# A change to a kernel

A Trainium2 kernel in raw Bass. Each change is traced through the code before it is run; then its result is given, and at the end why.

## The inputs

From the reference program:

~~~python
D_MODEL = 1024
BATCH = 1
SEQ = 512
DEPTH = 2
DEC_BATCH = 1
DEC_SEQ = 2048
PAST_LEN = 128
H_A = 6
HEAD_A = 64
A_W = H_A * HEAD_A
LORA_W = 64
LORA_A = 64
DECAY_SCALE = math.exp(-0.5)
H_B = 6
D_NOPE = 64
D_ROPE = 32
D_QK = D_NOPE + D_ROPE
D_V = 64
B_W = H_B * D_V
Q_RANK = 192
KV_RANK = 128
ROPE_THETA = 10000.0
Q_BLOCK = 128
C_GROUPS = 4
C_W = 256
C_GW = C_W // C_GROUPS
CHUNK = 128
D_MIX = A_W + B_W + C_W
CONV_W = 3
A_CONV_COLS = 3 * A_W + 2 * LORA_W + 2 * LORA_A
IN_COLS = A_CONV_COLS + A_W + Q_RANK + KV_RANK + D_ROPE + B_W + 3 * C_W
NORM_EPS = 1e-6
GN_EPS = 64e-5
kernel_name = "hybrid_rwkv7_mla_gmlp_encoder"
_drawn_inputs = setup_inputs
def setup_inputs(seed: int = 0) -> dict:
    key = jax.random.key(seed)
    ks = jax.random.split(key, 32)
    n = lambda i, shape: jax.random.normal(ks[i], shape, jnp.float32)
    D = D_MODEL
    conv_base = jnp.array([0.25, 1.0, 0.25], jnp.float32)[None, :, None]
    return {
        'x_prompt': n(0, (BATCH, SEQ, D)),
        'x_sample': n(1, (DEC_BATCH, DEC_SEQ, D)),
        'c_prompt': n(2, (BATCH, D)),
        'c_sample': n(3, (DEC_BATCH, D)),
        'norm_w': 1.0 + 0.02 * n(4, (DEPTH, D)),
        'ada_w': n(5, (DEPTH, D, 3 * D)) * (0.5 * D ** -0.5),
        'ada_b': 0.1 * n(6, (DEPTH, 3 * D)),
        'w_in': n(7, (DEPTH, D, IN_COLS)) * D ** -0.5,
        'conv_a': conv_base + 0.1 * n(8, (DEPTH, CONV_W, A_CONV_COLS)),
        'decay_w0': 0.5 * n(9, (DEPTH, 2, A_W)),
        'decay_up': n(10, (DEPTH, 2, LORA_W, A_W)) * (0.5 * LORA_W ** -0.5),
        'iclr_a0': 0.5 * n(11, (DEPTH, 2, A_W)),
        'iclr_up': n(12, (DEPTH, 2, LORA_A, A_W)) * (0.5 * LORA_A ** -0.5),
        'k_k': 0.85 + 0.05 * n(13, (DEPTH, A_W)),
        'k_a': 1.0 + 0.05 * n(14, (DEPTH, A_W)),
        'r_k': 0.1 * n(15, (DEPTH, H_A, HEAD_A)),
        'gn_w': 1.0 + 0.02 * n(16, (DEPTH, A_W)),
        'gn_b': 0.02 * n(17, (DEPTH, A_W)),
        'q_norm_w': 1.0 + 0.02 * n(18, (DEPTH, Q_RANK)),
        'w_uq': n(19, (DEPTH, Q_RANK, H_B * D_QK)) * Q_RANK ** -0.5,
        'kv_norm_w': 1.0 + 0.02 * n(20, (DEPTH, KV_RANK)),
        'w_ukv': n(21, (DEPTH, KV_RANK, H_B * (D_NOPE + D_V))) * KV_RANK ** -0.5,
        'qk_q_norm_w': 1.0 + 0.02 * n(22, (DEPTH, D_QK)),
        'qk_k_norm_w': 1.0 + 0.02 * n(23, (DEPTH, D_QK)),
        'sgu_ln_w': 1.0 + 0.02 * n(24, (DEPTH, C_W)),
        'sgu_ln_b': 0.02 * n(25, (DEPTH, C_W)),
        'w_s': n(26, (DEPTH, C_GROUPS, CHUNK, CHUNK)) * (0.5 * CHUNK ** -0.5),
        'b_s': 1.0 + 0.1 * n(27, (DEPTH, C_GROUPS, CHUNK)),
        'w_out': n(28, (DEPTH, D_MIX, D)) * D_MIX ** -0.5,
    }
def setup_inputs(seed=0):
    import zlib
    import numpy as np
    out = dict(_drawn_inputs(seed))
    spreads = {}
    factors = {'norm_w': 3.784,
     'decay_up': 3.206,
     'k_k': 200.0,
     'k_a': 3.819,
     'gn_w': 187.608,
     'gn_b': 190.743,
     'q_norm_w': 26.461,
     'w_uq': 3.477,
     'kv_norm_w': 29.683,
     'qk_q_norm_w': 29.965,
     'qk_k_norm_w': 27.729,
     'sgu_ln_w': 52.528,
     'sgu_ln_b': 48.112,
     'b_s': 12.842}
    for name, (base, spread) in spreads.items():
        noise = np.random.default_rng([zlib.crc32(name.encode()), seed]).standard_normal(out[name].shape)
        drawn = base * np.exp(spread * noise) if base else spread * noise
        out[name] = __import__('jax').numpy.asarray(drawn.astype(out[name].dtype))
    for name, factor in factors.items():
        out[name] = (out[name] * factor).astype(out[name].dtype)
    return out
~~~

## The kernel

This version passes the check below. Parts that the changes do not touch are left out, as marked.

~~~python
import itertools
import math
from contextlib import ExitStack, contextmanager
import numpy as np
import concourse.bass as bass
from concourse import mybir
F32 = mybir.dt.float32
ALU = mybir.AluOpType
ACT = mybir.ActivationFunctionType
AX = mybir.AxisListType
P = 128
D = 1024
KD = D // P
T0, T1 = 512, 2048
T = T0 + T1
G = 512
NG = T // G
TPG = G // P
NT = T // P
LAYERS = 2
HA, DH = 6, 64
BA = HA * DH // P
CH = 64
NCONV = 11
# ... lines 25 to 27 left out
HB, DQK, DN, DR, DV = 6, 96, 64, 32, 64
# ... lines 29 to 31 left out
SUB = 32
C_NORM, C_CONV, C_W0, C_A0, C_KK, C_KA, C_RK, C_GNW, C_GNB, C_QN, C_KVN, C_BS, C_QKW, C_ADAB, C_ALL = np.cumsum(
    [0, 8, 33, 6, 6, 3, 3, 3, 3, 3, 2, 1, 4, 2, 16]).tolist()
R_ADAB, R_QKW, R_LNW, R_LNB, R_ALL = np.cumsum([0, 3 * D, 2 * DQK, CW, CW]).tolist()
K_ID, K_BD, K_MA, K_KX, K_LV, K_RST, K_HS, K_HT, K_ALL = np.cumsum(
# ... lines 37 to 39 left out
        self.order, self.at, self.n, self.banks, self.base = [], {}, {"act": 0, "dve": 0}, banks, base
    def add(self, label, engine):
        self.n[engine] += 1
        self.at[label] = len(self.order)
# ... lines 44 to 55 left out
def stage(nc, names):
    with ExitStack() as ctx:
        sems = [ctx.enter_context(nc.semaphore(f"{n}_{next(STAGES)}")) for n in names.split()]
        with nc.Block() as block:
            yield (block, *sems)
        for s in sems:
            nc.sync.sem_clear(s)
        nc.all_engine_barrier()
# ... lines 64 to 72 left out
def build(nc, d):
    ctx = ExitStack()
    with ctx:
        def sb(name, shape, c=ctx):
            return c.enter_context(nc.sbuf_tensor(name, shape, F32))
        ps = ctx.enter_context(nc.psum_tensor("ps", [P, 8, 512], F32))
        kc = sb("kc", [P, K_ALL])
        cols = [sb(f"col{l}", [P, C_ALL]) for l in range(LAYERS)]
        sg = sb("sg", [P, KD, 2])
        amod = sb("amod", [P, 2, 2, KD])
        eps = sb("eps", [P, 4])
        ident = kc[:, K_ID:K_ID + P]
        sems = [dict(nc=nc, d=d, ps=ps, kc=kc, col=cols[l], amod=amod, eps=eps, ident=ident) for l in range(LAYERS)]
        wt_in = ctx.enter_context(nc.semaphore("wt_in"))
        late_in = ctx.enter_context(nc.semaphore("late_in"))
        for l in range(LAYERS):
            with nc.sbuf_tensor(f"w_tokens{l}", [P, KD, WT], F32) as wt:
                with nc.sbuf_tensor(f"w_features{l}", [P, KD, WF], F32) as wf:
                    feature_projection(l, wf, wt, wt_in, cols, sg, **sems[l])
                token_projection(l, wt, wt_in, **sems[l])
            rwkv_scan(l, **sems[l])
            with ExitStack() as weights:
                late = [weights.enter_context(nc.sbuf_tensor(f"{n}{l}", shape, F32))
# ... lines 96 to 116 stand in the diff
    uses = Uses()
    order = []
    for g in range(NG):
        if g == 0:
            order += [("h", 0, k) for k in range(KD)]
        for m in blocks:
# ... lines 123 to 126 left out
            order.append(("gate", 0, 0))
    for u in order:
# ... lines 129 to 135 stand in the diff
        return G + 1 if g == NG - 1 else G
    with ExitStack() as ctx:
        def sb(name, shape):
            return ctx.enter_context(nc.sbuf_tensor(f"feat{l}_" + name, shape, F32))
        x = sb("x", [P, TPG, D])
# ... lines 141 to 145 left out
        ss = sb("ss", [P, 3, TPG])
        squares = sb("squares", [P, D])
# ... lines 148 to 157 stand in the diff
            def emptied(eng, u):
                name, n = uses.emptied(u)
                eng.wait_ge(out_of[name], n)
            @block.sync
            def _(sp):
                def load_x(g):
                    if g:
                        sp.wait_ge(filled, uses.ready(("h", g - 1, KD - 1)))
                    sp.dma_start(x[:, :, :], (d["x"] if l == 0 else d["xs"])[g * G:(g + 1) * G, :].rearrange("(j p) n -> p j n", p=P)).then_inc(x_in, 16)
                def store_conv(g, m):
                    n = NCONV * g + m
                    sp.wait_ge(conv, n + 1)
                    sp.dma_start(d["zf"][m * P:(m + 1) * P, g * G + 1:g * G + 1 + width(g)], co[n % NO][:, 0:width(g)]).then_inc(o_sent[n % NO], 16)
                def store_gate(g, m):
                    n = BA * g + m
                    emptied(sp, ("f", g, NCONV + m))
                    sp.dma_start(d["zf"][(NCONV + m) * P:(NCONV + m + 1) * P, g * G + 2:g * G + 2 + G], go[n % 2][:, :]).then_inc(g_sent[n % 2], 16)
                load_x(0)
                if l == 0:
# ... lines 177 to 183 stand in the diff
                    sp.wait_ge(made, 1)
                sp.dma_start(ada_g, d["ada_w"][:, l * KD:(l + 1) * KD, 2 * D:3 * D]).then_inc(ada_g_in, 16)
                for g in range(NG):
# ... lines 187 to 194 left out
                    if g == 0:
                        sp.wait_ge(gate_s, 1)
                        emptied(sp, ("gate", 0, 0))
                        for c in range(2):
                            sp.dma_start(d["gate"][:, 512 * c:512 * (c + 1)], gr[64 * c:64 * c + 2, :]).then_inc(gate_sent, 16)
                        sp.wait_ge(filled, uses.ready(("gate", 0, 0)))
                        sp.dma_start(wt[:, :, :], d["w_t"][:, l * KD:(l + 1) * KD, :]).then_inc(wt_in, 16)
                sp.wait_ge(gate_sent, 32)
# ... lines 203 to 238 left out
            def _(a):
# ... lines 240 to 247 left out
                def middle(g, m):
# ... lines 249 to 252 left out
                    a.activation(co[n % NO][:, 0:width(g)], z[n % NS][:, 1:1 + width(g)], ACT.Copy,
                                 scale=col[:, C_CONV + NCONV + m:C_CONV + NCONV + m + 1]).then_inc(centre, 1)
                if l == 0:
                    a.dma_start(ct[:, :, :], d["c"]).then_inc(c_in, 16)
                    for n in range(LAYERS):
                        a.dma_start(cols[n][:, :], d["cols"][n * P:(n + 1) * P, :]).then_inc(c_in, 16)
                    a.dma_start(kc[:, :], d["consts"]).then_inc(consts_in, 16)
                for c in range(2):
                    n0 = R_ADAB + 2 * D + 512 * c
                    a.dma_start(gb[64 * c:64 * c + 2, :], d["rows"][l:l + 1, n0:n0 + 512].to_broadcast([2, 512])).then_inc(bias_in, 16)
                if l == 0:
# ... lines 264 to 269 stand in the diff
                        b = ps[:, uses.bank(("f", g, m)), :]
                        if m < NCONV:
# ... lines 272 to 275 left out
                            a.activation(z[n % NS][:, 2:G + 2], b, ACT.Copy).then_inc(act_out, 1)
                        else:
# ... lines 278 to 280 left out
                            a.activation(go[n % 2][:, :], b, ACT.Copy).then_inc(act_out, 1)
# ... lines 282 to 286 left out
            def _(v):
# ... lines 288 to 299 left out
                def side_taps(g, m):
                    n = NCONV * g + m
                    out, src, w = co[n % NO], z[n % NS], width(g)
                    before, after = (col[:, C_CONV + t * NCONV + m:C_CONV + t * NCONV + m + 1] for t in (0, 2))
                    v.wait_ge(centre, n + 1)
                    if g == T0 // G:
                        v.scalar_tensor_tensor(out[:, 0:1], src[:, 0:1], before, out[:, 0:1], ALU.mult, ALU.add)
                        v.scalar_tensor_tensor(out[:, 2:w], src[:, 2:w], before, out[:, 2:w], ALU.mult, ALU.add).then_inc(tapped, 1)
                        v.wait_ge(tapped, n + 1)
                        v.scalar_tensor_tensor(out[:, 1:w], src[:, 3:w + 2], after, out[:, 1:w], ALU.mult, ALU.add).then_inc(conv, 1)
                    else:
                        v.scalar_tensor_tensor(out[:, 0:w], src[:, 0:w], before, out[:, 0:w], ALU.mult, ALU.add).then_inc(tapped, 1)
                        v.wait_ge(tapped, n + 1)
                        v.scalar_tensor_tensor(out[:, 0:w], src[:, 2:w + 2], after, out[:, 0:w], ALU.mult, ALU.add).then_inc(conv, 1)
                v.memset(carry[:, 0, :, :], 0.0).then_inc(zeroed, 1)
                if l == 0:
                    v.memset(eps[:, 0:3], -0.5).then_inc(setd, 1)
                    v.memset(eps[:, 3:4], 1.0).then_inc(setd, 1)
                normalise(0)
# ... lines 319 to 324 stand in the diff
                    modulate(0, k)
                for g in range(NG):
                    for m in blocks:
# ... lines 328 to 333 left out
                    if g == 0:
                        u = ("gate", 0, 0)
                        v.wait_ge(bias_in, 32)
                        v.wait_ge(filled, uses.ready(u))
                        for c in range(2):
                            rows = slice(64 * c, 64 * c + 2)
                            v.tensor_tensor(gr[rows, :], ps[rows, uses.bank(u), :], gb[rows, :], ALU.add).then_inc(dve_out if c else gate_s, 1)
            @block.tensor
            def _(pe):
                if l == 0:
                    pe.wait_ge(consts_in, 16)
                for u in order:
# ... lines 346 to 349 left out
                    if l == 0 and u == ("h", 0, BANK_M):
                        pe.wait_ge(silu, 1)
                        for n in range(KD):
# ... lines 353 to 358 stand in the diff
                        if i == 0:
                            pe.wait_ge(normed, TPG * (g + 1))
                        for j in range(TPG):
                            last = pe.transpose(b[:, j * P:(j + 1) * P], x[:, j, i * P:(i + 1) * P], ident)
                    elif name == "gate":
                        pe.wait_ge(ada_g_in, 16)
                        for k in range(KD):
                            for c in range(2):
                                last = pe.matmul(b[64 * c:64 * c + 2, :], sg[:, k, :], ada_g[:, k, 512 * c:512 * (c + 1)], start=(k == 0), stop=(k == KD - 1))
# ... lines 368 to 375 left out
                    last.then_inc(filled, 1)
def token_projection(l, wt, wt_in, nc, d, ps, kc, col, amod, eps, ident):
    NC8 = G // CH
    NB, NH = 3, 3
    HALF = (slice(0, CH), slice(CH, P))
# ... lines 381 to 384 left out
    tiles = Uses(4, 0)
# ... lines 386 to 411 left out
    with ExitStack() as ctx:
        def sb(name, shape):
            return ctx.enter_context(nc.sbuf_tensor(f"prep{l}_" + name, shape, F32))
# ... lines 415 to 426 left out
        sg = sb("sg", [P, BA, G])
# ... lines 428 to 430 left out
        sc = sb("sc", [P, BA, 4, G])
# ... lines 432 to 434 left out
        Z = sb("Z", [NP, SUB, 2 * SUB])
        prod = sb("prod", [NP, 2 * 256])
        with stage(nc, "up h_in0 h_in1 h_in2 rk_in0 rk_in1 val_in low_in ga_in z_filled z_out piece_sent0 piece_sent1 piece_sent2 "
# ... lines 438 to 444 left out
            def half(tensor, e):
# ... lines 446 to 455 left out
                    return sp.dma_start(tile_, d["zf"][m0 * P:m1 * P, g * G + 2:g * G + 2 + G].rearrange("(m p) t -> p m t", p=P))
# ... lines 457 to 557 left out
            def _(a):
# ... lines 559 to 570 left out
                def powers(g, e):
                    a.wait_ge(decayed, 2 * g + e + 1)
                    at = 1 if e == 0 else 0
                    a.activation(pw[:, :, :, at:at + CH], ip[:, :, :].rearrange("p m (c t) -> p m c t", t=CH), ACT.Exp, scale=-DECAY).then_inc(inverse, 1)
                    a.activation(ip[:, :, :], ip[:, :, :], ACT.Exp, scale=DECAY).then_inc(inverse, 1)
                def blocks_out(g, e):
                    if g:
                        a.wait_ge(l_sent, 16 * 2 * TPG * g)
                    for pair in range(2):
# ... lines 580 to 582 left out
                        for n in range(P // SUB):
                            rows = slice(SUB * n, SUB * (n + 1))
# ... lines 585 to 647 left out
            def _(pe):
# ... lines 649 to 669 left out
                def blocks(g, e):
                    pe.wait_ge(scaled_out, 2 * g + e + 1)
                    for pair in range(2):
# ... lines 673 to 675 left out
                        for j in range(2):
                            for m in range(BA):
                                for p in range(2):
                                    t0 = (2 * pair + j) * P + CH * p
                                    for o in range(2):
                                        c0 = CH * (BA * j + m)
                                        rows, cols_ = sc[HALF[o], m, 0, t0:t0 + CH], sc[HALF[o], m, 2, t0:t0 + CH]
                                        if e:
                                            rows, cols_ = cols_, rows
# ... lines 685 to 729 left out
            def _(v):
# ... lines 731 to 745 left out
                def direction(g, e):
                    at, before = (1, 0) if e == 0 else (0, 1)
# ... lines 748 to 770 left out
                def solve(g):
# ... lines 772 to 777 left out
                    flat = Z[:, :, :].rearrange("p i c -> p (i c)")
# ... lines 779 to 798 left out
                for g in range(NG):
# ... lines 800 to 808 left out
                    for m in range(BA):
                        u = ("bonus", g, m)
                        v.wait_ge(filled, uses.ready(u))
                        v.tensor_tensor(val[:, m, :], ps[:, uses.bank(u), :], val[:, m, :], ALU.mult).then_inc(dve_out, 1)
                    decay_sums(g, 0)
                    for m in range(BA):
                        u = ("inv", g, m)
                        v.wait_ge(filled, uses.ready(u))
                        v.tensor_tensor(kk[:, m, :], ps[:, uses.bank(u), :], kk[:, m, :], ALU.mult).then_inc(dve_out, 1)
                    v.wait_ge(dve_out, 2 * BA * (g + 1))
                    direction(g, 0)
                    v.wait_ge(silu, g + 1)
                    for m in range(BA):
                        last = v.scalar_tensor_tensor(val[:, m, :], val[:, m, :], col[:, C_GNB + m:C_GNB + m + 1], ga[:, m, :], ALU.add, ALU.mult)
# ... lines 823 to 826 left out
                    direction(g, 1)
                solve(NG - 1)
# ... lines 829 to 835 stand in the diff
    def fresh(q, e):
        return q in ((0, T0 // P) if e == 0 else (0, T1 // P))
# ... lines 838 to 841 left out
    def step(q):
        nxt = q + 1
        more = nxt < NT
        T = [[("T", nxt, m)] if more else [] for m in range(BA)]
        A = [[("A", nxt, m)] if more else [] for m in range(BA)]
        ys, xts = solve(nxt) if more else ([], [])
# ... lines 848 to 856 left out
    last_q = NT - 1
# ... lines 858 to 863 left out
    at, emptied_by, bank_of, bank_before = {}, {}, {}, {}
# ... lines 865 to 868 left out
        at[u], emptied_by[u] = n, (eng, counts[eng])
# ... lines 870 to 877 left out
    with ExitStack() as ctx:
        def sb(name, shape):
            return ctx.enter_context(nc.sbuf_tensor(f"scan{l}_" + name, shape, F32))
        src = [sb(f"src{n}", [P, 2, BA, 4, P]) for n in range(3)]
        vf = [sb(f"vf{n}", [P, 2, BA, P]) for n in range(2)]
        pend = [sb(f"pend{n}", [P, 2, BA, 2]) for n in range(3)]
# ... lines 884 to 890 left out
        xc = [sb(f"xc{n}", [P, 2, 2, HA * SUB]) for n in range(2)]
# ... lines 892 to 896 left out
        S = [sb(f"S{n}", [P, 2, BA, CH]) for n in range(4)]
# ... lines 898 to 911 left out
        sq = work[:, 0:NH2 * DQK].rearrange("p (h f) -> p h f", f=DQK)
        rt = work[:, 0:2 * NH2 * DR].rearrange("p (n h f) -> p n h f", n=2, h=NH2)
# ... lines 914 to 924 stand in the diff
            def wait_for(eng, *label):
                name, n = emptied_by[label]
                eng.wait_ge(emptied[name], n)
            def wait_pe(eng, *label):
# ... lines 929 to 940 stand in the diff
                            t0 = tile(q, e) * P + CH * p
# ... lines 942 to 948 stand in the diff
                    sp.dma_start(rope[:, q % 2, :], d["rope"][rows, :]).then_inc(z_in[q % 2], 16)
# ... lines 950 to 956 left out
                def store_out(q):
                    wait_for(sp, "O", q)
                    for s in range(2):
                        for p in range(2):
                            e = p ^ s
# ... lines 962 to 974 stand in the diff
                        if q:
                            wait_pe(sp, "R", q - 1, 1)
                            sp.wait_ge(pend_m, q)
# ... lines 978 to 984 stand in the diff
                        load_z(q + 2)
# ... lines 986 to 990 left out
                sp.wait_ge(qk_sent, 16 * NT)
# ... lines 992 to 998 stand in the diff
                        for s in range(2):
                            at_mask = K_KX + (2 * kind + s) * CH
                            mask = kc[:, at_mask:at_mask + CH].rearrange("p (n c) -> p n c", c=SUB).unsqueeze(1).to_broadcast([P, HA, CH // SUB, SUB])
                            block_ = xc[q % 2][:, kind, s, :].rearrange("p (h c) -> p h c", c=SUB).unsqueeze(2).to_broadcast([P, HA, CH // SUB, SUB])
                            p.tensor_tensor(tensor[q % 2][:, s, :, :].rearrange("p h (n c) -> p h n c", c=SUB), block_, mask, ALU.mult).then_inc(spread, 1)
                def between_blocks(q):
                    wait_for(p, "A", q, BA - 1)
                    for s in range(2):
                        if q:
                            wait_pe(p, "Y", q - 1, s)
# ... lines 1009 to 1015 stand in the diff
                        for e in range(2):
                            last = p.tensor_copy(pends[q % 2][:, s, e, :], pend[q % 3][:, e, :, s ^ e])
                    last.then_inc(pend_m, 1)
                def weighted_tables(q):
# ... lines 1020 to 1022 left out
                    for n in range(2):
                        angle = rope[:, q % 2, n * DR:(n + 1) * DR].unsqueeze(1).unsqueeze(1).to_broadcast([P, 2, HB, DR])
                        last = p.tensor_tensor(tw[:, n, :, :, :], wr[:, n, :, :].unsqueeze(2).to_broadcast([P, 2, HB, DR]), angle, ALU.mult)
# ... lines 1026 to 1031 left out
                def head_roots(q):
                    p.wait_ge(summed, q + 1)
# ... lines 1034 to 1041 left out
                turned = wr[:, 0, :, :].rearrange("p s (x f) -> p s x f", x=2)
# ... lines 1043 to 1055 left out
            def _(a):
# ... lines 1057 to 1065 left out
                for u in order:
# ... lines 1067 to 1125 left out
                    elif name == "QK":
                        (n,) = rest
                        a.activation(qT[:, HB * n:HB * (n + 1), :].rearrange("p (k h) t -> p k (h t)", k=2), pair(u, 3 * P)[0:DQK, :, :], ACT.Copy,
                                     scale=col[0:DQK, C_QKW + n:C_QKW + n + 1]).then_inc(act_out, 1)
            @block.vector
            def _(v):
# ... lines 1132 to 1142 left out
                part = qk[:, :, DN:DQK]
                turned = part.rearrange("p h (x f) -> p h x f", x=2)[:, :, ::-1, :]
                def scale_heads(q):
                    v.wait_ge(roots, 2 * q + 2)
                    ch.link(v.tensor_tensor(qk[:, :, :], qk[:, :, :], sn[:, 0, :].unsqueeze(2).to_broadcast([P, NH2, DQK]), ALU.mult))
# ... lines 1148 to 1156 left out
                for u in order:
# ... lines 1158 to 1180 left out
                    elif name == "S":
# ... lines 1182 to 1199 left out
                        scaled.then_inc(dve_out, 1)
                    elif name == "O":
# ... lines 1202 to 1206 left out
                                                   ps[:, bank_of[u] + s, 0:HA * CH].rearrange("p (o m i) -> p o m i", o=2, i=CH),
                                                   o1[:, s, :, :].rearrange("p (o m) i -> p o m i", o=2), ALU.add)
# ... lines 1209 to 1219 stand in the diff
            @block.tensor
            def _(pe):
                pe.wait_ge(zeroed, 3)
                for u in order:
                    name, q, *rest = u
# ... lines 1225 to 1228 left out
                    b = ps[:, b0, :]
                    x, t, mt = src[q % 3], tok[q % 2], mats[q % 2]
# ... lines 1231 to 1237 stand in the diff
                    elif name == "A":
                        (m,) = rest
                        for kind in (2, 3):
                            for e in range(2):
                                for p in range(2):
                                    c0 = 256 * (p ^ e) + 128 * (kind - 2)
                                    for o in range(2):
                                        last = pe.matmul(ps[HALF[p], b0 + o, c0:c0 + 128], x[HALF[o], e, m, kind, HALF[p]],
                                                         x[HALF[o], e, m, 0:2, HALF[p]], start=True, stop=True)
                    elif name == "Y":
                        (s,) = rest
                        pe.wait_ge(masked, 2 * q + s + 1)
                        pe.wait_ge(spread, 4 * (q + 1))
# ... lines 1251 to 1335 left out
def mla_attention(l, late, late_in, nc, d, ps, kc, col, amod, eps, ident):
# ... lines 1337 to 1341 left out
    NS = len(slots)
# ... lines 1343 to 1352 left out
    due, at = [], 0
# ... lines 1354 to 1370 left out
    with ExitStack() as ctx:
        def sb(name, shape):
            return ctx.enter_context(nc.sbuf_tensor(f"att{l}_" + name, shape, F32))
# ... lines 1374 to 1384 left out
        sums = sb("sums", [P, 2, GROUPS, TPG, 2])
# ... lines 1386 to 1395 left out
        bank = lambda b: ps[:, b, :].rearrange("p (j c) -> p j c", c=P)
        with stage(nc, "in0 in1 first_in v_in0 v_in1 scored maxed exps turned act_t dve_t summed o_out o_turned normed sent0 sent1 zeroed chain") as (
                block, in0, in1, first_in, v_in0, v_in1, scored, maxed, exps, turned, act_t, dve_t, summed, o_out, o_turned, normed, sent0, sent1, zeroed, chain):
            arrived, v_in, sent = (in0, in1), (v_in0, v_in1), (sent0, sent1)
# ... lines 1400 to 1580 left out
def out_projection(l, late, late_in, cols, sg, nc, d, ps, kc, col, amod, eps, ident):
# ... lines 1582 to 1597 left out
    with ExitStack() as ctx:
        def sb(name, shape):
            return ctx.enter_context(nc.sbuf_tensor(f"fin{l}_" + name, shape, F32))
        R4 = range(TPG)
        gate = sb("gate", [P, 2, D])
# ... lines 1603 to 1605 left out
        x = [sb(f"x{j}", [P, D]) for j in R4]
# ... lines 1607 to 1609 left out
        tmp = sb("tmp", [P, 2, G])
        st = sb("st", [P, TPG, 8])
# ... lines 1612 to 1624 stand in the diff
            def wait_for(eng, label):
                name, n = uses.emptied(label)
# ... lines 1627 to 1629 left out
            @block.sync
            def _(sp):
                def load(n):
                    b = n % TPG
                    rows = slice(n * P, (n + 1) * P)
                    sp.dma_start(oa[b][:, 0, :], d["oa"][rows, :]).then_inc(arrived[b], 16)
                    sp.dma_start(oa[b][:, 1, :], d["oa"][T + n * P:T + (n + 1) * P, :]).then_inc(arrived[b], 16)
                    sp.dma_start(z[b][:, :], d["zt"][rows, Z_GB:WT]).then_inc(arrived[b], 16)
                    sp.dma_start(ob[b][:, :], d["ob"][rows, :]).then_inc(rest[b], 16)
                    sp.dma_start(x[b][:, :], residual_of[rows, :]).then_inc(rest[b], 16)
# ... lines 1640 to 1644 left out
                for s in range(2):
                    sp.dma_start(gate[:, s, :], d["gate"][s:s + 1, :].to_broadcast([P, D])).then_inc(gate_in, 16)
                for n in range(1, TPG):
                    load(n)
                for n in range(NT):
# ... lines 1650 to 1654 left out
                    sp.dma_start(result_to[n * P:(n + 1) * P, :], x[b][:, :]).then_inc(sent[b], 16)
                    if n + TPG < NT:
# ... lines 1657 to 1663 stand in the diff
            def _(a):
                def turned_out(u):
                    name, n = u
                    b0, nb = (3, 3) if name == "yb" else (6, 2)
                    a.wait_ge(filled, uses.ready(u))
                    a.activation(yT[n % TPG][:, b0:b0 + nb, :].rearrange("p b t -> p (b t)"), ps[:, uses.bank(u), 0:nb * P], ACT.Copy).then_inc(act_out, 1)
                for n in range(NT):
                    b, k = here(n)
                    a.wait_ge(arrived[b], 48 * k)
                    a.activation(z[b][:, 0:BW], z[b][:, 0:BW], ACT.Silu)
                    a.activation(z[b][:, GC_:GC_ + CW], z[b][:, GC_:GC_ + CW], ACT.Silu).then_inc(silu, 1)
                    a.wait_ge(cent, n + 1)
                    a.activation(oa[b][:, 1, :], oa[b][:, 0, :], ACT.Square, scale=DH ** -0.5).then_inc(squared, 1)
# ... lines 1677 to 1691 left out
            def _(v):
# ... lines 1693 to 1761 left out
                for n in range(NT):
# ... lines 1763 to 1772 left out
                        normalise(n + 1)
                        turn_a(n + 1)
# ... lines 1775 to 1780 stand in the diff
                def bank_free(u):
                    f = uses.former(u)
# ... lines 1783 to 1790 left out
                for u in order:
# ... lines 1792 to 1800 left out
                    elif name == "p":
                        wait_for(pe, ("ya", n))
                        wait_for(pe, ("yc", n))
                        last = product(n, c[0], b, KD // 2 if c[0] and n + 1 < NT else 0, KD)
                        if more and c[0] == 0 and 0 <= n - FIRST < KD:
# ... lines 1806 to 1814 stand in the diff
                        pe.wait_ge(ready, n + 1)
                        for m in range(nb):
                            last = pe.transpose(b[:, m * P:(m + 1) * P], turn[:, first + m * P:first + (m + 1) * P], ident)
                    last.then_inc(filled, 1)
def shape_constants():
# ... lines 1820 to 1824 left out
    half, j, i = a // CH, a % CH, np.arange(CH)[None, :]
    same = j // SUB == i // SUB
# ... lines 1827 to 1844 left out
def kernel(**i):
# ... lines 1846 to 1857 left out
    col = np.concatenate([cols(a["norm_w"]), cols(a["conv_a"]), cols(a["decay_w0"]),
                          cols(a["iclr_a0"]), cols(a["k_k"]), cols(a["k_a"]), cols(a["r_k"]), cols(a["gn_w"]),
                          cols(a["gn_b"]), cols(qn), cols(a["kv_norm_w"]), cols(a["b_s"]), qkw, cols(a["ada_b"][:, 0:2 * D])], axis=2)
    rows = np.concatenate([a["ada_b"], a["qk_q_norm_w"], a["qk_k_norm_w"],
# ... lines 1862 to 1888 left out
~~~

## The check

Each version is built for the chip and then run in the instruction-level simulator with its race detector on. The run must end, and the outputs must be finite and agree with the reference within bounds. A version can fail by a data race, a semaphore race, a deadlock, NaN or inf, wrong values, a read of memory that it has not written, or a refusal by the build. The simulator fills memory that was never written with NaN and refuses most reads of bytes that still belong to an earlier tile.

## Change 1, to the kernel above

~~~diff
--- before.py
+++ after.py
@@ -96,21 +96,28 @@
                         for n, shape in (("w_out", [P, KD, D]), ("w_gating", [P, CG, P]), ("ln", [P, 2, CW]))]
                 mla_attention(l, late, late_in, **sems[l])
                 out_projection(l, late, late_in, cols, sg, **sems[l])
-BANK_M = 7
-def modulation_products(pe, ps, piece, sg, n):
-    for m in range(2):
-        at = 4 * n + 2 * m
-        for k in range(KD):
-            last = pe.matmul(ps[:, BANK_M, at:at + 2], piece[:, k, m * P:(m + 1) * P], sg[:, k, :], start=(k == 0), stop=(k == KD - 1))
+BANK_M = 6
+def modulation_products(pe, ps, ada, sg, k):
+    for b in range(2):
+        for c in range(2):
+            at = 512 * (2 * b + c)
+            last = pe.matmul(ps[64 * c:64 * c + 2, BANK_M + b, :], sg[:, k, :], ada[:, at:at + 512], start=(k == 0), stop=(k == KD - 1))
+    return last
+def modulation_turned(pe, ps, rows, ident):
+    for b in range(2):
+        for m in range(4):
+            for c in range(2):
+                half, at = slice(64 * c, 64 * c + 2), 2 * (4 * b + m)
+                last = pe.transpose(ps[:, BANK_M + c, at:at + 2], rows[half, 512 * b + m * P:512 * b + (m + 1) * P], ident[half, 64 * c:64 * c + 2])
     return last
 def modulation_columns(v, ps, col, amod, summed):
-    made = ps[:, BANK_M, 0:4 * KD].rearrange("p (m s) -> p s m", s=2)
-    bias = lambda n: col[:, C_ADAB + n * KD:C_ADAB + (n + 1) * KD].unsqueeze(1).to_broadcast([P, 2, KD])
-    v.tensor_tensor(amod[:, :, 0, :], made[:, :, KD:2 * KD], bias(1), ALU.add).then_inc(summed, 1)
+    made = ps[:, BANK_M:BANK_M + 2, 0:16].rearrange("p c (b m s) -> p b s c m", b=2, s=2)
+    column = lambda at: col[:, at:at + KD].rearrange("p (c m) -> p c m", c=2).unsqueeze(1).to_broadcast([P, 2, 2, 4])
+    scale, shift = (amod[:, :, n, :].rearrange("p s (c m) -> p s c m", c=2) for n in range(2))
+    v.tensor_tensor(scale, made[:, 1, :, :, :], column(C_ADAB + KD), ALU.add).then_inc(summed, 1)
     v.wait_ge(summed, 1)
-    v.scalar_tensor_tensor(amod[:, :, 0, :], amod[:, :, 0, :], 1.0, col[:, C_NORM:C_NORM + KD].unsqueeze(1).to_broadcast([P, 2, KD]),
-                           ALU.add, ALU.mult).then_inc(summed, 1)
-    v.tensor_tensor(amod[:, :, 1, :], made[:, :, 0:KD], bias(0), ALU.add).then_inc(summed, 1)
+    v.scalar_tensor_tensor(scale, scale, 1.0, column(C_NORM), ALU.add, ALU.mult).then_inc(summed, 1)
+    v.tensor_tensor(shift, made[:, 0, :, :, :], column(C_ADAB), ALU.add).then_inc(summed, 1)
 def feature_projection(l, wf, wt, wt_in, cols, sg, nc, d, ps, kc, col, amod, eps, ident):
     NS, NO = 4, 4
     blocks = list(range(NFB))
@@ -129,7 +136,7 @@
         uses.add(u, "act" if u[0] == "f" else "dve")
     NA = 5
     flat = wt[:, :, :].rearrange("p k n -> p (k n)")
-    ada = [flat[:, 2 * D * n:2 * D * (n + 1)].rearrange("p (k c) -> p k c", k=KD) for n in range(NA)]
+    ada = [flat[:, 2 * D * n:2 * D * (n + 1)] for n in range(NA)]
     ada_g = flat[:, 0:KD * D].rearrange("p (k n) -> p k n", k=KD)
     parts = [(0, 1), (1, 2), (2, 4), (4, 8), (8, NFB)]
     def width(g):
@@ -148,10 +155,11 @@
         ct = sb("ct", [P, KD, 2])
         gb = sb("gb", [P, 512])
         gr = sb("gr", [P, 512])
+        mrows = sb("mrows", [P, 2 * 512]) if l == 0 else None
         with stage(nc, "x_in zeroed square_sums roots normed filled act_out dve_out edges centre tapped conv kept0 kept1 o0 o1 o2 o3 g0 g1 "
-                       "c_in consts_in bias_in setd silu part0 part1 part2 part3 part4 used made amod_s ada_g_in gate_s gate_sent wf0 wf1 wf2 wf3 wf4") as (
+                       "c_in consts_in bias_in setd silu part0 part1 part2 part3 part4 used made rows_s turned amod_s ada_g_in gate_s gate_sent wf0 wf1 wf2 wf3 wf4") as (
                 block, x_in, zeroed, square_sums, roots, normed, filled, act_out, dve_out, edges, centre, tapped, conv, kept0, kept1, o0, o1, o2, o3, g0, g1,
-                c_in, consts_in, bias_in, setd, silu, part0, part1, part2, part3, part4, used, made, amod_s, ada_g_in, gate_s, gate_sent, wf0, wf1, wf2, wf3, wf4):
+                c_in, consts_in, bias_in, setd, silu, part0, part1, part2, part3, part4, used, made, rows_s, turned, amod_s, ada_g_in, gate_s, gate_sent, wf0, wf1, wf2, wf3, wf4):
             out_of = {"act": act_out, "dve": dve_out}
             kept, o_sent, g_sent = (kept0, kept1), (o0, o1, o2, o3), (g0, g1)
             part, wf_in = (part0, part1, part2, part3, part4), (wf0, wf1, wf2, wf3, wf4)
@@ -177,7 +185,7 @@
                     for n in range(KD):
                         if n >= NA:
                             sp.wait_ge(used, n - NA + 1)
-                        sp.dma_start(ada[n % NA], d["ada_w"][:, 0:KD, 2 * P * n:2 * P * (n + 1)]).then_inc(part[n % NA], 16)
+                        sp.dma_start(ada[n % NA], d["ada_w"][:, n, 0:2 * D]).then_inc(part[n % NA], 16)
                 for n, (m0, m1) in enumerate(parts):
                     sp.dma_start(wf[:, :, m0 * P:m1 * P], d["w_f"][:, l * KD:(l + 1) * KD, m0 * P:m1 * P]).then_inc(wf_in[n], 16)
                 if l == 0:
@@ -264,6 +272,10 @@
                     a.wait_ge(c_in, 16 * (1 + LAYERS))
                     a.activation(sg[:, :, :], ct[:, :, :], ACT.Silu).then_inc(silu, 1)
                 square(0)
+                if l == 0:
+                    a.wait_ge(made, 1)
+                    for b in range(2):
+                        a.activation(mrows[64:66, 512 * b:512 * (b + 1)], ps[64:66, BANK_M + b, :], ACT.Copy).then_inc(rows_s, 1)
                 for g in range(NG):
                     for m in blocks:
                         a.wait_ge(filled, uses.ready(("f", g, m)))
@@ -319,6 +331,9 @@
                 if l == 0:
                     v.wait_ge(c_in, 16 * (1 + LAYERS))
                     v.wait_ge(made, 1)
+                    for b in range(2):
+                        v.tensor_copy(mrows[0:2, 512 * b:512 * (b + 1)], ps[0:2, BANK_M + b, :]).then_inc(rows_s, 1)
+                    v.wait_ge(turned, 1)
                     modulation_columns(v, ps, col, amod, amod_s)
                     v.wait_ge(amod_s, 3)
                 for k in range(KD):
@@ -353,6 +368,8 @@
                             pe.wait_ge(part[n % NA], 16 * (n // NA + 1))
                             last = modulation_products(pe, ps, ada[n % NA], sg, n)
                             last.then_inc(made if n == KD - 1 else used, 1)
+                        pe.wait_ge(rows_s, 4)
+                        modulation_turned(pe, ps, mrows, ident).then_inc(turned, 1)
                         pe.wait_ge(amod_s, 3)
                     b = ps[:, uses.bank(u), :]
                     if name == "h":
@@ -829,7 +846,7 @@
 def rwkv_scan(l, nc, d, ps, kc, col, amod, eps, ident):
     NH2 = 2 * HB
     HALF = (slice(0, CH), slice(CH, P))
-    ARRIVALS = 16 * 14
+    ROWS, BLOCKS = 16 * 4, 16 * 10
     heads = [(o, m) for o in range(2) for m in range(BA)]
     def tile(q, e):
         return q if e == 0 else NT - 1 - q
@@ -914,11 +931,11 @@
         qT = work[0:DQK, :].rearrange("p (h t) -> p h t", t=P)
         def pair(u, n):
             return ps[:, bank_of[u]:bank_of[u] + 2, 0:n]
-        with stage(nc, "zeroed loaded in0 in1 in2 z_in0 z_in1 filled act_out dve_out spread masked pend_m "
+        with stage(nc, "zeroed loaded rows_in0 rows_in1 rows_in2 blocks_in0 blocks_in1 z_in0 z_in1 filled act_out dve_out spread masked pend_m "
                        "o_sent0 o_sent1 chain va_sent qk_sent c_sums c_roots rope_keys squared tables weighted summed roots rotated") as (
-                block, zeroed, loaded, in0, in1, in2, z_in0, z_in1, filled, act_out, dve_out, spread, masked, pend_m,
+                block, zeroed, loaded, rows_in0, rows_in1, rows_in2, blocks_in0, blocks_in1, z_in0, z_in1, filled, act_out, dve_out, spread, masked, pend_m,
                 o_sent0, o_sent1, chain, va_sent, qk_sent, c_sums, c_roots, rope_keys, squared, tables, weighted, summed, roots, rotated):
-            arrived = (in0, in1, in2)
+            rows_in, blocks_in = (rows_in0, rows_in1, rows_in2), (blocks_in0, blocks_in1)
             z_in = (z_in0, z_in1)
             o_sent = (o_sent0, o_sent1)
             emptied = {"act": act_out, "dve": dve_out}
@@ -929,12 +946,13 @@
                 eng.wait_ge(filled, at[label] + 1)
             @block.sync
             def _(sp):
-                def load(q):
+                def load_rows(q):
+                    toks = [slice(tile(q, e) * P, (tile(q, e) + 1) * P) for e in range(2)]
                     for e in range(2):
-                        toks = slice(tile(q, e) * P, (tile(q, e) + 1) * P)
-                        sp.dma_start(src[q % 3][:, e, :, :, :].rearrange("p m k t -> p (m k) t"), d["sc"][e * P:(e + 1) * P, :, toks]).then_inc(arrived[q % 3], 16)
-                        sp.dma_start(vf[q % 2][:, e, :, :], d["zf"][2 * BA * P:3 * BA * P, tile(q, e) * P + 2:tile(q, e) * P + P + 2].rearrange("(m p) t -> p m t", p=P)).then_inc(arrived[q % 3], 16)
-                        sp.dma_start(pend[q % 3][:, e, :, :], d["pe"][e * BA * P:(e + 1) * BA * P, tile(q, e) * 2:tile(q, e) * 2 + 2].rearrange("(m p) t -> p m t", p=P)).then_inc(arrived[q % 3], 16)
+                        sp.dma_start(src[q % 3][:, e, :, :, :].rearrange("p m k t -> p (m k) t"), d["sc"][e * P:(e + 1) * P, :, toks[e]]).then_inc(rows_in[q % 3], 16)
+                    for e in range(2):
+                        sp.dma_start(vf[q % 2][:, e, :, :], d["zf"][2 * BA * P:3 * BA * P, tile(q, e) * P + 2:tile(q, e) * P + P + 2].rearrange("(m p) t -> p m t", p=P)).then_inc(rows_in[q % 3], 16)
+                def load_blocks(q):
                     for s in range(2):
                         for p in range(2):
                             e = p ^ s
@@ -942,7 +960,9 @@
                             for kind in range(2):
                                 rows = ((kind * 2 + e) * NG + t0 // G) * BA * (G // SUB)
                                 blocks = d["xi"][rows:rows + BA * (G // SUB), :].rearrange("(q n) (i c) -> (n i) q c", q=BA, i=SUB)
-                                sp.dma_start(xc[q % 2][HALF[p], kind, s, :].rearrange("p (q c) -> p q c", q=BA), blocks[t0 % G:t0 % G + CH, :, :]).then_inc(arrived[q % 3], 16)
+                                sp.dma_start(xc[q % 2][HALF[p], kind, s, :].rearrange("p (q c) -> p q c", q=BA), blocks[t0 % G:t0 % G + CH, :, :]).then_inc(blocks_in[q % 2], 16)
+                    for e in range(2):
+                        sp.dma_start(pend[q % 3][:, e, :, :], d["pe"][e * BA * P:(e + 1) * BA * P, tile(q, e) * 2:tile(q, e) * 2 + 2].rearrange("(m p) t -> p m t", p=P)).then_inc(blocks_in[q % 2], 16)
                 def load_z(q):
                     rows = slice(q * P, (q + 1) * P)
                     sp.dma_start(zb[:, q % 2, :], d["zt"][rows, 0:Z_GB]).then_inc(z_in[q % 2], 16)
@@ -962,13 +982,15 @@
                             row = e * T + tile(q, e) * P + CH * p
                             sp.dma_start(d["oa"][row:row + CH, :], out[q % 2][HALF[p], s, :]).then_inc(o_sent[q % 2], 16)
                 load_z(0)
-                load(0)
+                load_rows(0)
+                load_blocks(0)
                 sp.dma_start(wuq[:, :, :], d["w_uq"][:, l * 2:(l + 1) * 2, :]).then_inc(loaded, 16)
                 sp.dma_start(wkv[:, :], d["w_ukv"][l * P:(l + 1) * P, :]).then_inc(loaded, 16)
                 for side in range(2):
                     w0 = R_QKW + side * DQK + DN
                     sp.dma_start(wr[:, 0, side, :], d["rows"][l:l + 1, w0:w0 + DR].to_broadcast([P, DR])).then_inc(loaded, 16)
-                load(1)
+                load_rows(1)
+                load_blocks(1)
                 load_z(1)
                 for q in range(NT):
                     if q + 2 < NT:
@@ -978,7 +1000,8 @@
                         else:
                             wait_pe(sp, "A", 0, BA - 1)
                         sp.wait_ge(spread, 4 * q + 4)
-                        load(q + 2)
+                        load_rows(q + 2)
+                        load_blocks(q + 2)
                     store_values(q)
                     if q + 2 < NT:
                         sp.wait_ge(rotated, q + 1)
@@ -992,7 +1015,7 @@
             @block.gpsimd
             def _(p):
                 def spread_blocks(q):
-                    p.wait_ge(arrived[q % 3], ARRIVALS * (q // 3 + 1))
+                    p.wait_ge(blocks_in[q % 2], BLOCKS * (q // 2 + 1))
                     if q >= 2:
                         wait_pe(p, "W1", q - 2)
                     for kind, tensor in ((1, XT), (0, X)):
@@ -1009,7 +1032,7 @@
                         p.tensor_tensor(LT[s][:, :, :], mats[q % 2][:, :, s, 0, :],
                                         kc[:, K_LV:K_LV + CH].unsqueeze(1).to_broadcast([P, HA, CH]), ALU.mult).then_inc(masked, 1)
                 def order_pend(q):
-                    p.wait_ge(arrived[q % 3], ARRIVALS * (q // 3 + 1))
+                    p.wait_ge(blocks_in[q % 2], BLOCKS * (q // 2 + 1))
                     if q >= 2:
                         wait_for(p, "S", q - 2, 1)
                     for s in range(2):
@@ -1209,11 +1232,11 @@
                         last.then_inc(dve_out, 1)
                     if name == "U" and rest == [0]:
                         head_sums(q)
-                    if name == "S" and rest == [0]:
-                        scale_heads(q)
                     if name == "A" and q and rest == [2]:
+                        scale_heads(q - 1)
                         rotate(q - 1)
                     if u == ("U", last_q, 1):
+                        scale_heads(last_q)
                         rotate(last_q)
                     if name == "XT" and rest == [1]:
                         shared_keys(q)
@@ -1231,7 +1254,7 @@
                     if name == "T":
                         (m,) = rest
                         if m == 0:
-                            pe.wait_ge(arrived[q % 3], ARRIVALS * (q // 3 + 1))
+                            pe.wait_ge(rows_in[q % 3], ROWS * (q // 3 + 1))
                         for e in range(2):
                             for n, block_ in enumerate((x[:, e, m, 0, :], vf[q % 2][:, e, m, :], x[:, e, m, 2, :], x[:, e, m, 3, :])):
                                 last = pe.transpose(ps[:, b0 + e, n * P:(n + 1) * P], block_, ident)
@@ -1612,13 +1635,14 @@
         sm = sb("sm", [P, TPG, 3, HA])
         rv = sb("rv", [P, 2, TPG])
         more = l + 1 < LAYERS
-        ada = sb("ada", [P, KD, KD, 2 * P]) if more else None
-        FIRST = 10
+        ada = sb("ada", [P, KD, 2 * D]) if more else None
+        mrows = sb("mrows", [P, 2 * 512]) if more else None
+        FIRST = 9
         with stage(nc, "in0 in1 in2 in3 rest0 rest1 rest2 rest3 gate_in gates silu yb_s filled act_out dve_out stats rsv lnd yc_s cent squared vars rsn ya_s added chain sent0 sent1 sent2 sent3 "
-                       "a0 a1 a2 a3 a4 a5 a6 a7 made amod_s") as (
+                       "a0 a1 a2 a3 a4 a5 a6 a7 made rows_s turned amod_s") as (
                 block, in0, in1, in2, in3, rest0, rest1, rest2, rest3, gate_in, gates, silu, yb_s, filled, act_out, dve_out, stats, rsv, lnd, yc_s, cent,
                 squared, vars_, rsn, ya_s, added, chain, sent0, sent1, sent2, sent3,
-                a0, a1, a2, a3, a4, a5, a6, a7, made, amod_s):
+                a0, a1, a2, a3, a4, a5, a6, a7, made, rows_s, turned, amod_s):
             arrived, rest, sent = (in0, in1, in2, in3), (rest0, rest1, rest2, rest3), (sent0, sent1, sent2, sent3)
             ada_in = (a0, a1, a2, a3, a4, a5, a6, a7)
             emptied = {"act": act_out, "dve": dve_out}
@@ -1657,7 +1681,7 @@
                         sp.wait_ge(sent[b], 16 * k)
                         load(n + TPG)
                     if more and n < KD:
-                        sp.dma_start(ada[:, n, :, :], d["ada_w"][:, (l + 1) * KD:(l + 2) * KD, 2 * P * n:2 * P * (n + 1)]).then_inc(ada_in[n], 16)
+                        sp.dma_start(ada[:, n, :], d["ada_w"][:, (l + 1) * KD + n, 0:2 * D]).then_inc(ada_in[n], 16)
                 for b in R4:
                     sp.wait_ge(sent[b], 16 * NG)
             @block.scalar
@@ -1775,6 +1799,11 @@
                     residual(n, 1)
                     if more and n == FIRST + KD - 1:
                         v.wait_ge(made, 1)
+                        for b in range(2):
+                            v.tensor_copy(mrows[0:2, 512 * b:512 * (b + 1)], ps[0:2, BANK_M + b, :]).then_inc(rows_s, 1)
+                            v.tensor_copy(mrows[64:66, 512 * b:512 * (b + 1)], ps[64:66, BANK_M + b, :]).then_inc(rows_s, 1)
+                    if more and n == FIRST + KD:
+                        v.wait_ge(turned, 1)
                         modulation_columns(v, ps, cols[l + 1], amod, amod_s)
             @block.tensor
             def _(pe):
@@ -1806,9 +1835,14 @@
                             last.then_inc(filled, 1)
                             k = n - FIRST
                             pe.wait_ge(ada_in[k], 16)
-                            last = modulation_products(pe, ps, ada[:, k, :, :], sg, k)
+                            last = modulation_products(pe, ps, ada[:, k, :], sg, k)
                             if k == KD - 1:
                                 last.then_inc(made, 1)
+                            continue
+                        if more and c[0] == 0 and n == FIRST + KD:
+                            last.then_inc(filled, 1)
+                            pe.wait_ge(rows_s, 4)
+                            modulation_turned(pe, ps, mrows, ident).then_inc(turned, 1)
                             continue
                     else:
                         turn, first, nb, ready = {"yb": (ob[j], 0, 3, yb_s), "ya": (oa[j][:, 0, :], 0, 3, ya_s), "yc": (z[j], V_, 2, yc_s)}[name]
~~~

### Trace

1. The diff, in order.
- `BANK_M` 7→6. `modulation_products` takes one contraction slice k and accumulates [2,512] rows into banks 6 and 7. `modulation_turned` is new. `modulation_columns` reads two banks.
- Feature stage: `ada` slots become flat, `mrows` is added (4 KiB per partition), and semaphores `rows_s` and `turned` are added. The DMA loads one k slice. ACT and DVE copy rows, and PE waits for 4 and transposes.
- Scan: `arrived` is split into `rows_in` (3, constant 64) and `blocks_in` (2, constant 160). `load` is split. `scale_heads` moves to `A` and the last `U`.
- `out_projection`: `ada` reshaped, `mrows` added, `FIRST` 10→9, copies after n=16, turn at n=17.

2. Product arithmetic. `d["ada_w"][:, n, 0:2 * D]` gives 2048 columns of slice n. The gate load indexes the same tensor as `l * KD:(l + 1) * KD, 2 * D:3 * D`, so the axes agree. `at = 512 * (2 * b + c)` gives 0, 512, 1024, 1536: b=0 is shift, b=1 is scale. The lhsT `sg[:, k, :]` is [128,2] and the rhs [128,512], so the output is [2,512] fp32, exactly one bank. Row starts 0 and 64 are legal column tiles. `start=(k == 0)` fires once for bank 6 and once for bank 7 in each of quadrants 0 and 2. By the Trainium skill's PSUM page the clear covers bank × written quadrants, so c=1 does not clear c=0.

3. Slots of `ada` in the feature stage. n=0..4 fill slots 0..4. n=5 waits `used` ≥ 1, posted by the last matmul of k=0. n=7 waits 3. PE waits `part[n % NA]` at 16 for n=0..4 and 32 for n=5..7. A second load of a slot follows PE's use of the first, so no mixed count is possible. The five slots take 40960 bytes; `ada_g` overwrites them only after `made` ≥ 1, posted at k=7.

4. Does any h unit already hold bank 6 or 7? The insertion is at `("h", 0, BANK_M)`, now ("h",0,6). Eight h units open the order, and the old code relied on h 7 being the first user of bank 7. So h0..h5 sit in 0..5, and h6 and h7 come after `amod_s` ≥ 3. Both banks are free during the modulation.

5. Row copies in layer 0. ACT reads `ps[64:66, ...]` and DVE reads `ps[0:2, ...]`, both after `made`. Is this a bank conflict? They may overlap in bank 6, but the partitions lie in quadrants 2 and 0; the Trainium skill's PSUM page reports different quadrants of one bank running clean. PE is silent there, blocked by `pe.wait_ge(rows_s, 4)`. The four increments are two from each engine, and 4 is the whole total, so one subset cannot stand for another.

6. Could ACT's new wait block what `made` needs? `made` needs `silu`, posted before, `normed` ≥ 4, which needs `square(0)`, issued before, and the DMAs. ACT's next work was a wait on ("f",0,0), itself later than h6. DVE has finished `normalise(0)` before `made`. PE needs `amod_s`; DVE needs `turned`; `turned` needs only `rows_s`. The chain has no cycle.

7. Turning. For b, m, c the input is `rows[64c:64c+2, 512b+128m : +128]`, [2,128], with identity `ident[half, 64c:64c+2]`, a true 2×2 identity on the diagonal block. The output is [128,2] at column 2(4b+m) of bank 6+c. Row tile 0 writes only bank 6 and row tile 64 only bank 7. The two-row-tiles-into-one-bank collision is avoided. The last trip b=1, m=3, c=1 gives columns 14:16 of bank 7. Exactly 0:16 of both banks is written before `made` reads it. `mrows` holds values in just the four partitions read: 0:2 from DVE and 64:66 from ACT, each for both b. `ident` is loaded: PE waited `consts_in`.

8. Columns. `"p c (b m s) -> p b s c m"` with b=2, s=2 makes m=4 and index 8b+2m+s, which matches. Feature block is 4c+m, matching `column`'s `(c m)` split. Shapes are [P,2,2,4] in every operand: three free dimensions, one PSUM input. The in-place second operation waits `summed` ≥ 1. The third touches shift only. Three increments meet the wait of 3.

9. Does `out_projection` keep the sum alive? k=0 is issued at p(9,0) and k=7 at p(16,0), with other units between. `ada_in[k]` has eight separate semaphores, loaded at n=0..7. The sums need banks 6 and 7 untouched by `uses` there; the old code needed bank 7 spared. The construction of that `uses` is among lines 1582 to 1597, left out. It stays open, unproved either way.

10. Turn in that stage. DVE ends trip n=16 with four copies, giving `rows_s` = 4. PE waits for them after p(17,0), whose `filled` is already posted. The copies need `residual(16, 1)`, hence p(16,1), before p(17,0) in order, and `turn_a(17)`, whose `ya` p(17,0) already requires. DVE waits `turned` after `residual(17, 1)`; PE reaches p(17,1) after turning. n=17 is below 20. No deadlock on the printed lines.

11. Scan counts. `load_rows`: 2 `src` + 2 `vf` = 4, so 64. `load_blocks`: 2·2·2 `xc` + 2 `pend` = 10, so 160. Both agree with the constants. For q=0, 1, 2 the block semaphores are 0, 1, 0 with waits 160, 160, 320; q=19 waits 1600 on semaphore 1, ten loads. Can q+2's increments help q's wait? `sp.wait_ge(spread, 4 * q + 4)` precedes `load_blocks(q + 2)`, and spreading q waited for all of q's increments. `order_pend(q)` may see later counts only for q=0, yet its data had landed before those DMAs were issued. `pend[(q+2) % 3]` is slot (q-1) % 3, released by `pend_m` ≥ q.

12. Rows. PE `T` reads `src` and `vf`, both under `rows_in`. `T` no longer waits for `xc` or `pend`; their visible readers, `spread_blocks` and `order_pend`, wait `blocks_in`. Reloading semaphore (q-1) % 3 at trip q follows R(q-1,1). For q=0 slot 2 is fresh.

13. `scale_heads` move. The old rotate at A(q,2) needed scaled heads, so scaling now sits immediately before it, for q-1, waiting 2(q-1)+2. At the end `scale_heads(last_q)` waits 40. `head_sums(last_q)` at U(19,0) precedes U(19,1). `sn` cannot be rewritten for q before `head_sums(q)`, later than A(q,2). Scale then rotate is a same-engine read after write; `ch.link` wraps the scale write. The body of `link` and the start of `rotate` are left out, so that wait cannot be shown, though the wrapper exists for chaining dependent operations.

14. Space: 4 KiB more in two stages; totals cannot be formed.

15. Weighing. No visible line yields a failure. The open places are bank 6 in `out_projection`, which would spoil the sums if rotated through, and the adjacent scale and rotate. The riskiest new access is the transposes' overwrite of banks still being copied by two engines; `pe.wait_ge(rows_s, 4)` closes it. The forecast is that the version passes.

Verdict before the run: it passes the check (chance of passing: 77 in 100).

### Result

The version passed the check.

## Why change 1 passed

A near version failed with a data race:

~~~text
PsumBankConflict: PSUM bank conflict (core 0): PE WRITE(ps) and the earlier PE WRITE(ps) both use PSUM bank 6, partitions 0-31, and nothing orders them: the earlier instruction is PE instruction #60 and engine PE is only synchronized with PE instructions through #56. PSUM collision: two Tensor Engine matmuls from different row tiles (stationary operands at SBUF partitions 0 and 64, tiling mode 32x128) write the same PSUM bank quadrant (partitions 0-127 and 0-127) without ordering. The PE array runs different row tiles of one tiling mode concurrently; on trn2 this is NRT error 1004 (PSUM_COLLISION) at 4 or more fp32 columns per matmul and silently wrong sums at 1-2 columns.
[cut]
~~~

From that version to this one:

~~~diff
--- before.py
+++ after.py
@@ -105,17 +105,18 @@
     return last
 def modulation_turned(pe, ps, rows, ident):
-    for m in range(2 * KD):
-        c, at = m // 4 % 2, 512 * (m // 8) + P * (m % 4)
-        half = slice(64 * c, 64 * c + 2)
-        last = pe.transpose(ps[:, BANK_M, 2 * m:2 * m + 2], rows[half, at:at + P], ident[half, 64 * c:64 * c + 2])
+    for b in range(2):
+        for m in range(4):
+            for c in range(2):
+                half, at = slice(64 * c, 64 * c + 2), 2 * (4 * b + m)
+                last = pe.transpose(ps[:, BANK_M + c, at:at + 2], rows[half, 512 * b + m * P:512 * b + (m + 1) * P], ident[half, 64 * c:64 * c + 2])
     return last
 def modulation_columns(v, ps, col, amod, summed):
-    made = ps[:, BANK_M, 0:4 * KD].rearrange("p (m s) -> p s m", s=2)
-    bias = lambda n: col[:, C_ADAB + n * KD:C_ADAB + (n + 1) * KD].unsqueeze(1).to_broadcast([P, 2, KD])
-    v.tensor_tensor(amod[:, :, 0, :], made[:, :, KD:2 * KD], bias(1), ALU.add).then_inc(summed, 1)
+    made = ps[:, BANK_M:BANK_M + 2, 0:16].rearrange("p c (b m s) -> p b s c m", b=2, s=2)
+    column = lambda at: col[:, at:at + KD].rearrange("p (c m) -> p c m", c=2).unsqueeze(1).to_broadcast([P, 2, 2, 4])
+    scale, shift = (amod[:, :, n, :].rearrange("p s (c m) -> p s c m", c=2) for n in range(2))
+    v.tensor_tensor(scale, made[:, 1, :, :, :], column(C_ADAB + KD), ALU.add).then_inc(summed, 1)
     v.wait_ge(summed, 1)
-    v.scalar_tensor_tensor(amod[:, :, 0, :], amod[:, :, 0, :], 1.0, col[:, C_NORM:C_NORM + KD].unsqueeze(1).to_broadcast([P, 2, KD]),
-                           ALU.add, ALU.mult).then_inc(summed, 1)
-    v.tensor_tensor(amod[:, :, 1, :], made[:, :, 0:KD], bias(0), ALU.add).then_inc(summed, 1)
+    v.scalar_tensor_tensor(scale, scale, 1.0, column(C_NORM), ALU.add, ALU.mult).then_inc(summed, 1)
+    v.tensor_tensor(shift, made[:, 0, :, :, :], column(C_ADAB), ALU.add).then_inc(summed, 1)
 def feature_projection(l, wf, wt, wt_in, cols, sg, nc, d, ps, kc, col, amod, eps, ident):
     NS, NO = 4, 4
~~~

The easiest place to break was `modulation_turned`. Its transposes alternate between `rows[half, ...]` at partitions 0:2 and at 64:66, so their stationary operands sit in two row tiles. Each output covers all 128 partitions.

The passing version writes `ps[:, BANK_M + c, at:at + 2]`: row tile 0 goes only to bank 6, row tile 64 only to bank 7. `made` then reads both with `ps[:, BANK_M:BANK_M + 2, 0:16]`, and `"p c (b m s) -> p b s c m"` puts block 4c+m back in place.

The near version wrote `ps[:, BANK_M, 2 * m:2 * m + 2]` for both halves, with c changing every four transposes and no wait between. The message names that pair: two PE writes to bank 6, "stationary operands at SBUF partitions 0 and 64", nothing ordering them.

The deciding rule is in the message and in the Trainium skill's PSUM page: different row tiles may not write one bank × quadrant at the same time. Each transpose writes 2 fp32 columns, which the message puts in the silently-wrong-sums range, not the error 1004 range. Chip behaviour of either version: not run.

The products use different column tiles instead (outputs at partitions 0 and 64, full 128-row contraction), so they share a bank in different quadrants.

The trace in hindsight. The forecast was right. Step 7 decided it: it recounted the outputs and found "Row tile 0 writes only bank 6 and row tile 64 only bank 7", the very difference from the near version. One detail in step 3 is wrong: `ada_g` is `flat[:, 0:KD * D]`, 32768 bytes per partition, so it overwrites slots 0 to 3 and not all five; the order it relies on, after `made`, still holds. Step 9 rested on left-out lines for the banks of `uses` in `out_projection`; step 13 on the unseen body of `ch.link` and start of `rotate`; step 14 had no total. The pass settles these for the simulator and the build: no conflict on bank 6, no race at scale and rotate, and enough space. Step 15 ranked the overwrite of rows still being copied as riskiest, closed by `pe.wait_ge(rows_s, 4)`; the near version shows the row-tile split was the sharper risk.

To carry over. When TensorE matmuls or transposes of one tiling mode take operands from different start partitions (0 and 64) with nothing ordering them, check that different row tiles do not write the same PSUM bank × quadrant, and that the reader's access pattern covers the banks in the matching order.
